# A change to a kernel

A Trainium2 kernel in raw Bass. Each change is traced through the code before it is run; then its result is given, and at the end why.

## The inputs

From the reference program:

~~~python
D_MODEL = 1024
BATCH = 1
SEQ = 128
DEPTH = 1
DEC_BATCH = 1
DEC_SEQ = 512
PAST_LEN = 128
GRID_W = 64
MLSTM_WIDTH = 1024
MLSTM_HEADS = 4
MLSTM_HEAD_DIM = MLSTM_WIDTH // MLSTM_HEADS
MLSTM_CHUNK = 64
S5_WIDTH = 512
S5_GROUP = 16
S5_GROUPS = S5_WIDTH // S5_GROUP
S5_STATE = 64
N_EXPERTS = 16
EXPERT_FF = 1536
CAPACITY_FACTOR = 2
N_DIRS = 2
N_MOD = 6
EPS = 1e-6
IN_SPLITS = [MLSTM_WIDTH, 2 * MLSTM_WIDTH, 3 * MLSTM_WIDTH, 4 * MLSTM_WIDTH,
             4 * MLSTM_WIDTH + 4 * MLSTM_HEADS,
             4 * MLSTM_WIDTH + 4 * MLSTM_HEADS + S5_WIDTH,
             4 * MLSTM_WIDTH + 4 * MLSTM_HEADS + S5_WIDTH + D_MODEL]
IN_COLS = 4 * MLSTM_WIDTH + 4 * MLSTM_HEADS + S5_WIDTH + 2 * D_MODEL
kernel_name = "hybrid_mlstm_s5_ec_diffusion_step"
~~~

The reference program's inputs, by name, type and shape:

~~~text
x_prompt: float32 [1, 128, 1024]
x_sample: float32 [1, 512, 1024]
state_mlstm_C: float32 [1, 1, 2, 4, 256, 256]
state_mlstm_n: float32 [1, 1, 2, 4, 256]
state_mlstm_m: float32 [1, 1, 2, 4]
state_s5_re: float32 [1, 1, 2, 32, 64]
state_s5_im: float32 [1, 1, 2, 32, 64]
c: float32 [1, 1024]
c_ctx: float32 [1024]
w_ada: float32 [1, 1024, 6144]
b_ada: float32 [1, 6144]
norm_mix: float32 [1, 1024]
norm_ffn: float32 [1, 1024]
w_in: float32 [1, 1024, 6672]
b_gate: float32 [1, 4, 4]
head_norm: float32 [1, 4, 256]
s5_a_re: float32 [1, 2, 32, 64]
s5_a_im: float32 [1, 2, 32, 64]
s5_log_dt: float32 [1, 2, 32]
s5_b_re: float32 [1, 32, 64, 16]
s5_b_im: float32 [1, 32, 64, 16]
s5_c_re: float32 [1, 2, 32, 16, 64]
s5_c_im: float32 [1, 2, 32, 16, 64]
s5_d: float32 [1, 512]
w_glu: float32 [1, 512, 512]
b_glu: float32 [1, 512]
w_pA: float32 [1, 1024, 1024]
w_pB: float32 [1, 512, 1024]
w_out: float32 [1, 1024, 1024]
w_router: float32 [1, 1024, 16]
b_router: float32 [1, 16]
w_e1: float32 [1, 16, 1024, 1536]
w_e3: float32 [1, 16, 1024, 1536]
w_e2: float32 [1, 16, 1536, 1024]
norm_final: float32 [1024]
~~~

## The kernel

This version passes the check below. Parts that the changes do not touch are left out, as marked.

~~~python
from contextlib import ExitStack
import numpy as np
import concourse.bass as bass
from concourse import mybir
F32 = mybir.dt.float32
F32R = mybir.dt.float32r
U32 = mybir.dt.uint32
I32 = mybir.dt.int32
ALU = mybir.AluOpType
ACT = mybir.ActivationFunctionType
AX = mybir.AxisListType
P = 128
# ... lines 13 to 18 left out
H, DH = 4, 256
# ... lines 20 to 49 left out
        self.eng, self.sem, self.n = eng, sem, 0
# ... lines 51 to 54 left out
def program(nc, ar, out):
    with ExitStack() as ctx:
# ... lines 57 to 59 left out
        def sem(name):
            if name not in sems:
                sems[name] = ctx.enter_context(nc.semaphore(name))
            return sems[name]
# ... lines 64 to 106 left out
        NU = 16
        NU_S5 = 13
        NCH = 4 * H + 2
        UNITS = 18
        def chunk_end(c):
            return UNITS * (c // 4) + ((4, 8, 13, 18)[c % 4] if c < 4 * H else (4, 6)[c - 4 * H])
# ... lines 113 to 146 left out
        landed, before, per_slot, last_in = [], [], [0] * (NSLOT + 1), [None] * (NSLOT + 1)
# ... lines 148 to 215 left out
        def act_gate(act, u, banks, stage):
            act.wait_ge(sem("gate_done"), u + 1)
            if u >= 2:
                act.wait_ge(sem(f"gate_out{u % 2}"), 16 * (u // 2))
            act.activation(stage[:, 0:LAT], PS[banks[0]][:, :], ACT.Sigmoid)
            act.activation(stage[:, LAT:TOK], PS[banks[1]][:, 0:CTX], ACT.Sigmoid).then_inc(sem("gate_sig"), 1)
        def store_gate(pool, u, stage):
            pool.wait_ge(sem("gate_sig"), u + 1)
            pool.dma_start(ar["gates"][u], stage).then_inc(sem(f"gate_out{u % 2}"), 16)
            if u % 2 and u // 2 + 2 < (NU_S5 + 1) // 2:
# ... lines 226 to 591 left out
        with ExitStack() as st:
# ... lines 593 to 627 left out
            def _(pool):
                for u in range(NU_S5):
                    store_gate(pool, u, gstage[u % 2])
            @block.tensor
            def _(pe):
                gates = iter(range(NU_S5))
# ... lines 634 to 686 left out
                def gate():
                    pe_gate(pe, next(gates), (4, 5))
# ... lines 689 to 728 left out
            def _(act):
                gates = iter(range(NU_S5))
                def gate():
                    u = next(gates)
# ... lines 733 to 835 left out
                        dve.wait_ge(sem("rows_turned"), 1)
                        c4 = PS[7][:, 0:NT * 24].rearrange("p (t x h) -> p t x h", t=NT, x=6)
                        dve.tensor_copy(colT[:, 0:4], c4[:, 0:4])
                        dve.tensor_copy(colT[:, 4, 0:2], c4[:, 4, 0:2])
                        dve.tensor_copy(colT[:, 4, 4:6], c4[:, 4, 4:6]).then_inc(sem("cols_taken"), 1)
                    dve.wait_ge(sem("lags_copied"), 4 * q + 4)
                    k0 = Kt[:, :, (L - 1) * GC:L * GC]
                    dve.tensor_tensor(k0, k0, kd[:], ALU.add).then_inc(sem("lags_ready"), 1)
                    if q + 1 < NQ:
                        coefficients_in(dve, v, q + 1)
                    dve.wait_ge(sem("v_copied"), 4 * q + 4)
                    dve.tensor_tensor(tz[:, 0], V[:, 0], Et[:, 0], ALU.mult)
                    dve.tensor_tensor(tz[:, 1], V[:, 1], Et[:, 1], ALU.mult)
                    dve.tensor_tensor(tz[:, 2], V[:, 1], Et[:, 0], ALU.mult)
                    v(dve.tensor_tensor(tz[:, 3], V[:, 0], Et[:, 1], ALU.mult))
                    dve.tensor_tensor(V[:, 0], tz[:, 0], tz[:, 1], ALU.add)
                    v(dve.tensor_tensor(V[:, 1], tz[:, 2], tz[:, 3], ALU.subtract))
                    for r in range(2):
                        v(dve.tensor_tensor_scan(Z[:, r].rearrange("p g n -> p (g n)"),
                                                 rt[:].rearrange("p g n -> p (g n)"),
                                                 V[:, r].rearrange("p g n -> p (g n)"), 0.0, ALU.mult, ALU.add))
                    dve.tensor_tensor(tz[:, 0], Z[:, 0], Et[:, 0], ALU.mult)
                    dve.tensor_tensor(tz[:, 1], Z[:, 1], Et[:, 1], ALU.mult)
                    dve.tensor_tensor(tz[:, 2], Z[:, 1], Et[:, 0], ALU.mult)
                    v(dve.tensor_tensor(tz[:, 3], Z[:, 0], Et[:, 1], ALU.mult))
                    dve.tensor_tensor(V[:, 0], tz[:, 0], tz[:, 1], ALU.subtract)
                    v(dve.tensor_tensor(V[:, 1], tz[:, 2], tz[:, 3], ALU.add))
                    dve.tensor_copy(xfin[:, :, g], V[:, :, :, NS_ - 1]).then_inc(sem("xfin_ready"), 1)
                    if q:
                        dve.wait_ge(sem("s5_y_done"), 2 * q)
                    else:
                        dve.wait_ge(sem("u_out1"), 32)
                    for r in range(2):
                        dve.tensor_copy(Xp[F, r, :, 0:JL], V[F, r, :, 0:JL])
                        dve.tensor_copy(Xp[F, r, :, JL:J], V[F, r, :, JL + 1:NS_ - 1])
                        dve.tensor_copy(Xp[B, r, :, 0:JL], V[B, r, :, 0:JL][:, :, ::-1])
                        ins = dve.tensor_copy(Xp[B, r, :, JL:J], V[B, r, :, JL + 1:NS_ - 1][:, :, ::-1])
                    ins.then_inc(sem("xp_copied"), 1)
                    dve_ada(dve, 4 + 2 * q, 7)
                    if q + 1 < NQ:
                        coefficients_out(dve, v, q + 1, 0)
                        coefficients_out(dve, v, q + 1, 1)
                dve_ada(dve, 11, 7)
        s5.close()
        haT = spare[:, 0:KD * TOK].rearrange("p (k t) -> p k t", k=KD)
        with ExitStack() as st:
            qk = sb("qk", [P, 2, 4, TOK], F32, st)
            vt = sb("vt", [P, 2, NT, DH + 1], F32, st)
            og = sb("og", [P, 2, NT, DH], F32, st)
            PW = LAT * 5 // 2 + CTX
            Pm = sb("Pm", [P, 2, PW], F32, st)
            negMd = sq
            Qs = rsb[:, 0:2 * (DH + 1)].rearrange("p (b n) -> p b n", b=2)
            nd = sb("nd", [P, 2, DH + 1], F32, st)
            rr = sb("rr", [P, 2], F32, st)
            hacc = sb("hacc", [P, NT, DH], F32, st)
            junk = sb("junk", [P, DH], F32, st)
            ssq = sb("ssq", [P, NT], F32, st)
            rs5 = sb("rs5", [P, NT], F32, st)
            C0 = sb("C0", [P, 4, DH + 1], F32, st)
            wk = sb("wk", [P, 2], F32, st)
            kw = spare[:, KD * TOK:KD * TOK + 2 * DH].rearrange("p (d n) -> p d n", d=2)
            Co = sb("Co", [P, 4, DH + 1], F32, st)
            selH = spare[0:H, KD * TOK + 2 * DH:KD * TOK + 2 * DH + H * P].rearrange("p (h n) -> p h n", h=H)
            zT = Pm[:].rearrange("p d n -> p (d n)")[:, 0:4 * TOK].rearrange("p (m t) -> p m t", m=4)
            wgl = qk[:, 1].rearrange("p m t -> p (m t)")[:, 0:4 * SW].rearrange("p (k n) -> p k n", k=4)
            sg = vt[:, 1].rearrange("p t n -> p (t n)")[:, 0:2 * TOK].rearrange("p (b t) -> p b t", b=2)
            block = st.enter_context(nc.Block())
            Cn = ar["Cn"].rearrange("d h (k p) n -> h d p k n", p=P)
            Cout = out["Cn"].rearrange("d h (k p) n -> h d p k n", p=P)
            OFF = {0: [0, 512, 896, 1152], 1: [0, 128, 384, 768]}
            @block.sync
            def _(sp):
                sp.dma_start(wgl.rearrange("p k n -> p (k n)"), ar["w_glu"]).then_inc(sem("wglu_in"), 16)
                load_weights(sp, CH_H + 2)
                for h in range(H):
                    if h:
                        load_weights(sp, CH_H + 2 * h + 3)
                        sp.wait_ge(sem("pv_done"), 10 * h)
                    for d in range(2):
# ... lines 916 to 931 stand in the diff
                    if u >= 3:
                        pe.wait_ge(sem("proj_copied"), u - 2)
                def turn_z(b):
                    if b >= 4:
                        pe.wait_ge(sem("z_in"), b - 3)
                    for i in range(4):
                        mm = pe.transpose(PS[4 + b % 4][:, i * J:(i + 1) * J],
                                          zC[:, 4 * (b % 2) + i, (b // 2) * P:(b // 2 + 1) * P], ident[0:J, 0:J])
                    mm.then_inc(sem("z_turned"), 1)
                def glu(m):
                    if m == 0:
                        pe.wait_ge(sem("wglu_in"), 16)
                        pe.wait_ge(sem("z_in"), 8)
                    if m >= 2:
                        pe.wait_ge(sem("glu_sig"), m - 1)
                    for k in range(4):
                        w = wgl[:, k, m * P:(m + 1) * P]
                        pe.matmul(PS[4 + m % 2][:, :], w, zT[:, k, 0:LAT], start=(k == 0), stop=(k == 3))
                        mm = pe.matmul(PS[6 + m % 2][:, 0:CTX], w, zT[:, k, LAT:TOK], start=(k == 0), stop=(k == 3))
                    mm.then_inc(sem("glu_done"), 1)
                def project_features(c, u):
                    pe.wait_ge(sem("w_low_ready"), c + 1)
                    high, low = chunk_high(c), chunk_low(c)
                    for m in range(high.shape[2] // P):
                        for x in range(2):
                            bank_free(u)
                            t = slice(x * TH, (x + 1) * TH)
                            n = slice(m * P, (m + 1) * P)
                            for k in range(KD):
                                pe.matmul(PS[u % 3][:, 0:TH], high[:, k, n], h_high[:, k, t], start=(k == 0), stop=False)
                                pe.matmul(PS[u % 3][:, 0:TH], high[:, k, n], h_low[:, k, t], start=False, stop=False)
                                mm = pe.matmul(PS[u % 3][:, 0:TH], low[:, k, n], h_high[:, k, t], start=False,
                                               stop=(k == 7))
                            mm.then_inc(sem("units_done"), 1)
                            u += 1
                def project_tokens(c, u):
                    pe.wait_ge(sem("w_low_ready"), c + 1)
                    high, low = chunk_high(c), chunk_low(c)
                    for t in range(NT):
                        bank_free(u)
                        tt = slice(t * P, (t + 1) * P)
                        for k in range(KD):
                            pe.matmul(PS[u % 3][:, 0:DH], h_high[:, k, tt], high[:, k, :], start=(k == 0), stop=False)
                            pe.matmul(PS[u % 3][:, 0:DH], h_high[:, k, tt], low[:, k, :], start=False, stop=False)
                            mm = pe.matmul(PS[u % 3][:, 0:DH], h_low[:, k, tt], high[:, k, :], start=False,
                                           stop=(k == 7))
                        mm.then_inc(sem("units_done"), 1)
                        u += 1
                def proj_qk(h):
                    project_features(4 * h, UNITS * h)
                    project_features(4 * h + 1, UNITS * h + 4)
                def proj_vo(h):
                    project_tokens(4 * h + 2, UNITS * h + 8)
                    project_tokens(4 * h + 3, UNITS * h + 13)
                def scores(h):
                    b = h % 2
                    if h:
                        pe.wait_ge(sem("co_ready"), 4 * h)
                        pe.wait_ge(sem("ha_ready"), 3 * h)
                    else:
                        pe.wait_ge(sem("sel_ready"), 1)
                        pe.wait_ge(sem("glu_sig"), 4)
                    for d in range(2):
                        pe.matmul(PS[3 + d][:, :], selH[:, h, :], negM[:, d, 0:LAT], start=True, stop=True)
                        mm = pe.matmul(PS[5][:, d * P:(d + 1) * P], selH[:, h, :], negM[:, d, LAT:TOK], start=True,
                                       stop=True)
                    mm.then_inc(sem("m_spread"), 1)
                    pe.wait_ge(sem("proj_copied"), UNITS * h + 8)
                    for s in range(NT):
                        if s == 4:
                            pe.wait_ge(sem("negmd_ready"), h + 1)
                        if 2 <= s < 4:
                            pe.wait_ge(sem("p_ready"), NT * h + s - 1)
                        for k in range(2):
                            if s < 4:
                                mm = pe.matmul(PS[6 + s % 2][:, :], qk[:, b, 2 + k, s * P:(s + 1) * P],
                                               qk[:, b, k, 0:LAT], start=(k == 0), stop=(k == 1))
                            else:
                                mm = pe.matmul(PS[5][:, 2 * P:3 * P], qk[:, b, 2 + k, LAT:TOK],
                                               qk[:, b, k, LAT:TOK], start=(k == 0), stop=(k == 1))
                        mm.then_inc(sem("scores_done"), 1)
                def values(h):
                    b = h % 2
                    pe.wait_ge(sem("p_ready"), NT * (h + 1))
                    pe.wait_ge(sem("proj_copied"), UNITS * h + 13)
# ... lines 1017 to 1019 left out
                    for n in range(10):
# ... lines 1021 to 1023 left out
                        if t < 4:
                            for k in range(2):
                                pe.matmul(PS[6 + d][:, 0:DH + 1], qk[:, b, k, t * P:(t + 1) * P],
# ... lines 1027 to 1038 left out
                def turn(h):
                    b = h % 2
                    pe.wait_ge(sem("proj_copied"), UNITS * (h + 1) + (16 if h + 1 < H else 4))
                    for k in range(2):
                        mm = pe.transpose(PS[0][:, k * P:(k + 1) * P], qk[:, b, 2 + k, LAT:TOK], ident)
# ... lines 1044 to 1053 left out
                    for n in range(4):
                        d, k = n // 2, n % 2
                        if n >= 2:
                            pe.wait_ge(sem("co_ready"), 4 * h + n - 1)
# ... lines 1058 to 1066 left out
                for h in range(H):
# ... lines 1068 to 1070 left out
                    else:
                        project_features(4 * H, UNITS * H)
# ... lines 1073 to 1075 left out
                    else:
                        project_features(4 * H + 1, UNITS * H + 4)
                    turn(h)
            @block.scalar
            def _(act):
# ... lines 1081 to 1095 left out
                def out_qk(h):
                    for j in range(8):
                        m, t = j // 2, slice(j % 2 * TH, (j % 2 + 1) * TH)
                        u = UNITS * h + j
                        act.wait_ge(sem("units_done"), u + 1)
                        act.activation(qk[:, h % 2, m, t], PS[u % 3][:, 0:TH], ACT.Copy,
                                       scale=DH ** -0.5 if m < 2 else 1.0).then_inc(sem("proj_copied"), 1)
                        if j % 4 == 0:
                            round_weights(4 * h + j // 4 + 1)
                def out_vo(h):
                    for j in range(2 * NT):
                        u = UNITS * h + 8 + j
                        act.wait_ge(sem("units_done"), u + 1)
                        if j < NT:
                            act.activation(vt[:, h % 2, j, 0:DH], PS[u % 3][:, 0:DH],
                                           ACT.Copy).then_inc(sem("proj_copied"), 1)
                        else:
                            act.activation(og[:, h % 2, j - NT, :], PS[u % 3][:, 0:DH],
                                           ACT.Sigmoid).then_inc(sem("proj_copied"), 1)
                        if j % NT == 0:
                            round_weights(4 * h + j // NT + 3)
                def out_gate(first, last):
                    for j in range(first, last):
                        u = UNITS * H + j
                        act.wait_ge(sem("units_done"), u + 1)
                        act.activation(qk[:, 0, j // 2, j % 2 * TH:(j % 2 + 1) * TH], PS[u % 3][:, 0:TH],
                                       ACT.Sigmoid).then_inc(sem("proj_copied"), 1)
# ... lines 1123 to 1154 left out
                def finish(h):
# ... lines 1156 to 1162 left out
                    if h:
                        act.wait_ge(sem("c_out"), 32 * h)
                    for n in range(4):
                        act.wait_ge(sem("c_done"), 4 * h + n + 1)
                        act.activation(Co[:, n, :], PS[6 + n % 2][:, 0:DH + 1], ACT.Copy).then_inc(sem("co_ready"), 1)
                act.wait_ge(sem("gate_out0"), 16 * 7)
                act.wait_ge(sem("gate_out1"), 16 * 6)
# ... lines 1170 to 1193 left out
            def _(dve):
# ... lines 1195 to 1219 left out
                def combine(h):
                    for n in range(10):
# ... lines 1222 to 1238 left out
                        dve.wait_ge(sem("proj_copied"), UNITS * h + 13 + t + 1)
# ... lines 1240 to 1245 left out
                    for t in range(NT):
                        ins = dve.tensor_scalar(hacc[:, t, :], hacc[:, t, :], rs5[:, t:t + 1], None, ALU.mult)
                    ins.then_inc(sem("hn_ready"), 1)
                    if h + 1 < H:
                        split_weights(4 * h + 7)
                        split_weights(4 * h + 8)
                    dve.wait_ge(sem("k_turned"), h + 1)
                    for d in range(2):
                        ins = dve.tensor_scalar(kw[:, d, :], PS[0][:, 0:2 * P], wk[:, d:d + 1], None, ALU.mult)
                    ins.then_inc(sem("kw_ready"), 1)
                for b in range(8):
                    dve.wait_ge(sem("z_turned"), b + 1)
                    dst = zT[:, b // 2, :].rearrange("p (j i) -> p i j", i=L)[:, 4 * (b % 2):4 * (b % 2) + 4, :]
                    dve.tensor_copy(dst, PS[4 + b % 4][:, 0:4 * J].rearrange("p (i j) -> p i j", i=4)
                                    ).then_inc(sem("z_in"), 1)
                for k in range(KD):
                    dve.wait_ge(sem("h_high_ready"), k + 1)
                    dve.tensor_tensor(h_low[:, k, :], hT[:, k, :], h_high[:, k, :].bitcast(F32),
                                      ALU.subtract).then_inc(sem("h_low_ready"), 1)
                split_weights(0)
                dve.wait_ge(sem("gelu"), 4)
                for m in range(4):
                    dve.wait_ge(sem("glu_sig"), m + 1)
                    dve.tensor_tensor(hbT[:, m, :], hbT[:, m, :], sg[:, m % 2, :], ALU.mult).then_inc(sem("hb_ready"), 1)
                dve.wait_ge(sem("hb_ready"), 4)
                dve.tensor_copy(selH[:], bc(ident[0:H, 0:H].unsqueeze(2), [H, H, P])).then_inc(sem("sel_ready"), 1)
                dve.memset(vt[:, :, :, DH:DH + 1], 1.0).then_inc(sem("ones_set"), 1)
                for c in range(1, 5):
                    split_weights(c)
                for h in range(H):
                    weigh(h)
                    for c in range(4 * h + 5, min(4 * h + 7, NCH)):
                        split_weights(c)
                    combine(h)
                    finish(h)
        moe_pieces = []
        for e in range(E + 1):
            for name in ("w1", "w3"):
                moe_pieces += [(name, e, c) for c in range(4) if e < E]
            moe_pieces += [("w2", e - 1, c) for c in range(4) if e]
        piece_at = {x: n for n, x in enumerate(moe_pieces)}
        flat = place[:].rearrange("p x n -> p (x n)")
        SLOTS = (12288, 15360, 8192, 0, 4096)
        ring_tail = []
        def ring(n):
            s = n % NR
            if s < len(SLOTS):
                return flat[:, SLOTS[s]:SLOTS[s] + PIECE]
            return ring_tail[0][:, s - len(SLOTS), :]
        def parts_before(s):
            return 16 * L if s < NQ else 0
        def pieces_of(s):
            return (len(moe_pieces) - s + NR - 1) // NR
        def load_piece(sp, n):
            name, e, c = moe_pieces[n]
            sp.dma_start(ring(n), ar["w_e" + name[1]][e, c]).then_inc(sem(f"part_in{n % NR}"), 16)
        with ExitStack() as st:
            mg = sb("mg", [P, KD, TOK], F32, st)
            sg = hT[:].rearrange("p (m j) t -> p m j t", m=2)
            tm = sb("tm", [P, 2, TH], F32, st)
            tmp = sb("tmp6", [P, TOK], F32, st)
            AHEAD, RING = 2, 3
            a_h = sb("a_h", [P, RING, TOK], F32R, st)
            a_l = sb("a_l", [P, RING, TOK], F32R, st)
            w_h = sb("w_h", [P, RING, 512], F32R, st)
            w_l = sb("w_l", [P, RING, 512], F32R, st)
            def operands(n):
                kind, m, k = steps[n]
                act_of = {"A": haT, "B": hbT, "O": mg}[kind]
                c = CH_O + m if kind == "O" else CH_M + m
                if kind in "AB":
                    return act_of[:, k, :], c, wslot_AB(c, kind)[:, k, :], 256, 0 if kind == "A" else 2
                return act_of[:, k, :], c, wslot(c)[:, k, :], 512, 0
            def after_step(n, kinds, leave):
                if n >= AHEAD:
                    kind, m, k = steps[n - AHEAD]
                    if kind in kinds and ends[kind + str(m)] == n - AHEAD + 1:
                        leave(kind, m)
            block = st.enter_context(nc.Block())
            @block.sync
            def _(sp):
                sp.dma_start(wr[:].rearrange("p k e -> p (k e)"), ar["w_router"]).then_inc(sem("wr_in"), 16)
                for x in range(2):
                    sp.wait_ge(sem(f"gate_out{x}"), 16 * NU // 2)
                def load_sigmoids(m):
                    sp.dma_start(sg[:, m % 2], ar["gates"][4 * m:4 * m + 4].rearrange("j p t -> p j t")
                                 ).then_inc(sem(f"sg_in{m % 2}"), 16)
                for m in range(2):
                    load_sigmoids(m)
                sp.dma_start(xT[:], ar["xpos"]).then_inc(sem("xpos_in"), 16)
                for m in range(2, 4):
                    sp.wait_ge(sem("branch_used"), 8 * (m - 1))
                    load_sigmoids(m)
                    load_weights(sp, CH_M + m + 2)
                load_weights(sp, len(plan))
                sp.wait_ge(sem("parts_ready"), ends["B3"])
                for n in range(3):
                    load_piece(sp, n)
                sp.wait_ge(sem("parts_ready"), ends["O0"])
                load_piece(sp, 3)
                sp.wait_ge(sem("parts_ready"), ends["O1"])
                load_piece(sp, 4)
            @block.tensor
            def _(pe):
                for n, (kind, m, k) in enumerate(steps):
                    _, _, _, width, j0 = operands(n)
                    pe.wait_ge(sem("parts_ready"), n + 1)
                    for j in range(width // P):
                        for x in range(2):
                            bank = 2 * (j0 + j) + x
                            if k == 0:
                                if kind == "O" and m:
                                    pe.wait_ge(sem("x2_ready"), j + 1)
                                elif m or kind == "O":
                                    pe.wait_ge(sem("branch_used"), 8 * (3 if kind == "O" else m - 1) + bank + 1)
                            for i, (wp, ap) in enumerate(((w_h, a_h), (w_h, a_l), (w_l, a_h))):
                                mm = pe.matmul(PS[bank][:, 0:TH], wp[:, n % RING, j * P:(j + 1) * P],
                                               ap[:, n % RING, x * TH:(x + 1) * TH], start=(k == 0 and i == 0),
                                               stop=(i == 2 and n + 1 == ends[kind + str(m)]))
                    mm.then_inc(sem("step_done"), 1)
                pe.wait_ge(sem("x2_ready"), 5)
                pe_mean_square(pe, 1)
                pe.wait_ge(sem("wr_in"), 16)
                for k in range(KD):
                    pe.wait_ge(sem("modulated"), 8 + k + 1)
                    pe.matmul(PS[2][0:E, :], wr[:, k, :], hT[:, k, 0:LAT], start=(k == 0), stop=(k == 7))
                    mm = pe.matmul(PS[3][0:E, 0:CTX], wr[:, k, :], hT[:, k, LAT:TOK], start=(k == 0), stop=(k == 7))
                mm.then_inc(sem("logits_done"), 1)
            @block.scalar
            def _(act):
                for n, (kind, m, k) in enumerate(steps):
                    a_raw, c, w_raw, width, _ = operands(n)
                    have_weights(act, c)
                    if kind == "O":
                        act.wait_ge(sem("mg_ready"), k // 2 + 1)
                    if n >= RING:
                        act.wait_ge(sem("step_done"), n - RING + 1)
                    act.activation(a_h[:, n % RING, :], a_raw, ACT.Copy)
                    act.activation(w_h[:, n % RING, 0:width], w_raw, ACT.Copy).then_inc(sem("high_ready"), 1)
                for k in range(KD):
                    act.wait_ge(sem("x2_ready"), k + 1)
                    act_square(act, 1, k)
                act_rms(act, 1, tmp)
                act_modulate(act, 1, hT)
            @block.vector
            def _(dve):
                v = chain(dve, "dve")
                def leave(kind, m):
                    dve.wait_ge(sem("step_done"), ends[kind + str(m)])
                    if kind == "A":
                        dve.wait_ge(sem(f"sg_in{m % 2}"), 16 * (m // 2 + 1))
                        for b in range(4):
                            t = slice((b % 2) * TH, (b % 2 + 1) * TH)
                            dve.tensor_tensor(mg[:, 2 * m + b // 2, t], sg[:, m % 2, b // 2, t], PS[b][:, 0:TH],
                                              ALU.mult).then_inc(sem("branch_used"), 1)
                    elif kind == "B":
                        for b in range(4):
                            t = slice((b % 2) * TH, (b % 2 + 1) * TH)
                            dve.wait_ge(sem("order_dve"), v.n)
                            dve.tensor_tensor(tm[:, b % 2, :], sg[:, m % 2, 2 + b // 2, t], PS[4 + b][:, 0:TH],
                                              ALU.mult).then_inc(sem("branch_used"), 1)
                            dve.wait_ge(sem("branch_used"), 8 * m + 4 + b + 1)
                            x = mg[:, 2 * m + b // 2, t]
                            ins = dve.tensor_tensor(x, x, tm[:, b % 2, :], ALU.add)
                            if b == 3:
                                ins.then_inc(sem("mg_ready"), 1)
                                dve.wait_ge(sem("mg_ready"), m + 1)
# ... lines 1413 to 1657 left out
                                    mm = pe.matmul(PS[y_bank(e) + j // 2][TJ * g:TJ * g + TJ, 256 * (j % 2):256 * (j % 2) + 256],
                                                   hidT[:, e % 2, j, TJ * (3 * c + b):TJ * (3 * c + b) + TJ],
                                                   w[:, b, 256 * g:256 * g + 256],
                                                   start=(c == 0 and b == 0 and j != 1), stop=(c == 3 and b == 2),
                                                   skip_group_check=True)
                        mm.then_inc(sem("piece_used"), 1)
                for e in range(E):
                    pe.wait_ge(sem("x_turned"), e + 1)
                    if e:
                        pe.wait_ge(sem("silu_ready"), e)
                    up("w1", e, 0)
                    if e:
                        pe.wait_ge(sem("hid_ready"), e)
                    up("w3", e, 3)
                    if e:
                        down(e - 1)
                down(E - 1)
            @block.scalar
            def _(act):
                for e in range(E):
                    act.wait_ge(sem("piece_used"), piece_at["w1", e, 3] + 1)
                    if e:
                        act.wait_ge(sem("hid_ready"), e)
                    for j in range(NJ):
                        ins = act.activation(sl[:, j, :], PS[j][:, 0:FC], ACT.Silu)
                    ins.then_inc(sem("silu_ready"), 1)
            @block.vector
            def _(dve):
                def take_y(e):
                    dve.wait_ge(sem("piece_used"), piece_at["w2", e, 3] + 1)
                    if e >= 2:
                        dve.wait_ge(sem(f"y_out{e % 2}"), 16 * (e // 2))
                    for j in range(NJ):
                        n = min(TJ, CAP - TJ * j)
                        for g in range(NG):
                            ins = dve.scalar_tensor_tensor(
                                ys[TJ * j:TJ * j + n, e % 2, 256 * g:256 * g + 256],
                                PS[y_bank(e) + j // 2][TJ * g:TJ * g + n, 256 * (j % 2):256 * (j % 2) + 256],
                                gvr[TJ * g:TJ * g + n, j, e:e + 1], gate2[TJ * g:TJ * g + n, j // 2, :],
                                ALU.mult, ALU.mult)
                    ins.then_inc(sem("y_ready"), 1)
                def turn_x(e):
                    dve.wait_ge(sem(f"xe_in{e % 2}"), 16 * NJ * (e // 2 + 1))
                    if e >= 2:
                        dve.wait_ge(sem("piece_used"), piece_at["w3", e - 2, 3] + 1)
                    dve.transpose(x[:, e % 2].rearrange("p j k c -> p (j k c)"),
                                  xe[:, e % 2].rearrange("p j d -> p (j d)")).then_inc(sem("x_turned"), 1)
                turn_x(0)
                dve.wait_ge(sem("gate2_ready"), 1)
                for e in range(E):
                    if e + 1 < E:
                        turn_x(e + 1)
                    dve.wait_ge(sem("silu_ready"), e + 1)
                    dve.wait_ge(sem("piece_used"), piece_at["w3", e, 3] + 1)
                    if e:
                        dve.wait_ge(sem("hidT_ready"), e)
                    for j in range(NJ):
                        ins = dve.tensor_tensor(hid[:, j, :], sl[:, j, :], PS[3 + j][:, 0:FC], ALU.mult)
                    ins.then_inc(sem("hid_ready"), 1)
                    dve.wait_ge(sem("hid_ready"), e + 1)
                    if e >= 2:
                        dve.wait_ge(sem("piece_used"), piece_at["w2", e - 2, 3] + 1)
                    dve.transpose(hidT[:, e % 2].rearrange("p j f -> p (j f)"), hid.rearrange("p j f -> p (j f)")
                                  ).then_inc(sem("hidT_ready"), 1)
                    if e:
                        take_y(e - 1)
                take_y(E - 1)
        moe.close()
        with ExitStack() as st:
            mt = sb("mt", [P, NT, D], F32, st)
            y = sb("y", [P, NT, D], F32, st)
            junk = sb("junk9", [P, D], F32, st)
            ss = sb("ss", [P, NT], F32, st)
            rs = sb("rs", [P, NT], F32, st)
            block = st.enter_context(nc.Block())
            @block.sync
            def _(sp):
                for t in range(NT):
                    sp.dma_start(mt[:, t, :], ar["moe"][t * P:(t + 1) * P, :]).then_inc(sem(f"part_in{t}"), 16)
                for t in range(NT):
                    sp.wait_ge(sem("y_done"), t + 1)
                    sp.dma_start(out["y"][t * P:(t + 1) * P, :], y[:, t, :]).then_inc(sem("out_done"), 16)
                sp.wait_ge(sem("out_done"), 16 * NT)
                sp.wait_ge(sem("c_out"), 32 * H)
            @block.scalar
            def _(act):
                def root(t):
                    act.wait_ge(sem("ms_inverse"), t + 1)
                    act.activation(rs[:, t:t + 1], ss[:, t:t + 1], ACT.Sqrt).then_inc(sem("rms_row"), 1)
                for t in range(NT):
                    act.wait_ge(sem(f"part_in{t}"), parts_before(t) + 16 * pieces_of(t) + 16)
                    if t:
                        act.wait_ge(sem("row_square"), t)
                    act.activation(junk[:], mt[:, t, :], ACT.Square, accum_out=ss[:, t:t + 1]
                                   ).then_inc(sem("row_square"), 1)
                    if t:
                        root(t - 1)
                root(NT - 1)
            @block.vector
            def _(dve):
                v = chain(dve, "dve")
                def finish(t):
                    dve.wait_ge(sem("rms_row"), t + 1)
                    dve.scalar_tensor_tensor(y[:, t, :], mt[:, t, :], rs[:, t:t + 1], nfin, ALU.mult,
                                             ALU.mult).then_inc(sem("y_done"), 1)
                dve.wait_ge(sem("nfin_in"), 16)
                for t in range(NT):
                    dve.wait_ge(sem("row_square"), t + 1)
                    v(dve.tensor_scalar(ss[:, t:t + 1], ss[:, t:t + 1], 1.0 / D, EPS, ALU.mult, ALU.add))
                    dve.reciprocal(ss[:, t:t + 1], ss[:, t:t + 1]).then_inc(sem("ms_inverse"), 1)
                    if t:
                        finish(t - 1)
                finish(NT - 1)
def _positions():
    q = D // 4
    n = np.arange(LAT)
    r, c = (n // 64).astype(np.float32), (n % 64).astype(np.float32)
    fr = (1.0 / (np.float32(10000.0) ** (np.arange(q, dtype=np.float32) / np.float32(q)))).astype(np.float32)
    er, ec = r[:, None] * fr, c[:, None] * fr
    return np.concatenate([np.sin(er), np.cos(er), np.sin(ec), np.cos(ec)], -1).astype(np.float32)
def _feature_major(a):
    return np.ascontiguousarray(np.asarray(a).reshape(a.shape[0], -1, P).transpose(2, 1, 0))
def _rows_of(w):
    return np.ascontiguousarray(w.reshape(-1, P, w.shape[1]).transpose(1, 0, 2)).reshape(P, -1)
def kernel(**inputs):
    import concourse.bacc as bacc
    from concourse.bass_utils import run_bass_kernel_spmd
    i = {k: np.asarray(v) for k, v in inputs.items()}
    col = lambda a, n: np.asarray(a).reshape(n, P).T
    both = lambda a: np.concatenate([a, a], 0)
    dirp = lambda a: np.asarray(a).reshape(2, GN, SP_).transpose(0, 2, 1).reshape(P, GN)
    c2 = np.stack([i["c"][0], i["c_ctx"]])
    arrays = {}
    arrays["par"] = np.concatenate([
        _feature_major(c2).reshape(P, 16), col(i["b_ada"][0], 48), col(i["norm_mix"][0], 8), col(i["norm_ffn"][0], 8),
        col(i["norm_final"], 8), col(i["head_norm"][0].reshape(-1), 8), col(i["b_glu"][0], 4),
        np.broadcast_to(i["b_router"][0][None], (P, E))], 1)
    arrays["consts"] = np.stack([np.eye(P), np.where(np.arange(P)[None] >= np.arange(P)[:, None], 0, -1e30),
                                 np.where(np.arange(P)[None] <= np.arange(P)[:, None], 0, -1e30)],
                                1).astype(np.float32)
    arrays["xT"] = _feature_major(np.concatenate([i["x_sample"][0], i["x_prompt"][0]], 0))
    at = _feature_major(_positions())
    arrays["pos"] = np.concatenate([at[:, 0:4, ::GRID_W].reshape(P, -1), at[:, 4:8, 0:GRID_W].reshape(P, -1)], 1)
    arrays["gbias"] = i["b_gate"][0].reshape(4 * H, 1)
    arrays["gpar"] = np.concatenate([i["b_gate"][0].T, i["state_mlstm_m"][0, 0].T], 1)
    ldt = np.repeat(i["s5_log_dt"][0], SP_, 0).reshape(P, GN)
    arrays["s5p"] = np.stack([dirp(i["s5_a_re"][0]), dirp(i["s5_a_im"][0]), ldt,
                              dirp(i["state_s5_re"][0, 0]), dirp(i["state_s5_im"][0, 0])], 1)
    arrays["s5bc"] = np.stack(
        [both(i[n][0].transpose(1, 0, 2)) for n in ("s5_b_re", "s5_b_im")]
        + [i[n][0].transpose(0, 3, 1, 2).reshape(P, GN, GC) for n in ("s5_c_re", "s5_c_im")], 1)
    arrays["s5d"] = i["s5_d"][0].reshape(GN, GC).T
    arrays["Cn"] = np.concatenate([i["state_mlstm_C"][0, 0], i["state_mlstm_n"][0, 0][..., None]], -1)
    w_in, w_out, w_pA, w_pB = i["w_in"][0], i["w_out"][0], i["w_pA"][0], i["w_pB"][0]
    arrays["w_ada"] = np.stack([_rows_of(i["w_ada"][0][:, 512 * c:512 * c + 512]) for c in [0, 2, 1, 3] + list(range(4, 12))])
    arrays["w_u"] = _rows_of(w_in[:, C_U:C_U + SW])
    arrays["w_g"] = _rows_of(np.pad(w_in[:, C_G:C_G + 16], ((0, 0), (0, 16))))
    side = lambda a, b, n, m: np.concatenate([w_in[:, a + n * m:a + n * m + n], w_in[:, b + n * m:b + n * m + n]], 1)
    arrays["w_qk"] = np.stack([_rows_of(side(C_Q, C_K, DH, h)) for h in range(H)])
    arrays["w_vo"] = np.stack([_rows_of(side(C_V, C_O, DH, h)) for h in range(H)])
    arrays["w_gate"] = np.stack([_rows_of(w_in[:, c + 256 * m:c + 256 * m + 256]) for m in range(4)
                                 for c in (C_GA, C_GB)])
    arrays["w_gtail"] = _rows_of(np.concatenate([w_in[:, C_GA + 896:C_GA + 1024], w_in[:, C_GB + 768:C_GB + 1024]], 1))
    arrays["w_pAB"] = np.stack([np.concatenate([_rows_of(w[:, c:c + 256]) for w in (w_pA, w_pB)], 1)
                                for c in range(0, D, 256)])
    arrays["w_out"] = np.stack([_rows_of(w_out[:, c:c + 512]) for c in range(0, D, 512)])
    arrays["w_glu"] = _rows_of(i["w_glu"][0])
# ... lines 1825 to 1831 left out
    ar = {k: nc.dram_tensor(k + "_dram", a.shape, mybir.dt.from_np(a.dtype), kind="ExternalInput").ap()
          for k, a in arrays.items()}
    ar["moe"] = nc.dram_tensor("moe_dram", (TOK, D), F32, kind="Internal").ap()
    ar["xpos"] = nc.dram_tensor("xpos_dram", (P, KD, TOK), F32, kind="Internal").ap()
    ar["gates"] = nc.dram_tensor("gates_dram", (16, P, TOK), F32, kind="Internal").ap()
    ar["u"] = nc.dram_tensor("u_dram", (SW, TOK), F32, kind="Internal").ap()
    ar["h2"] = nc.dram_tensor("h2_dram", (TOK, D), F32, kind="Internal").ap()
# ... lines 1839 to 1848 left out
~~~

## The check

Each version is built for the chip and then run in the instruction-level simulator with its race detector on. The run must end, and the outputs must be finite and agree with the reference within bounds. A version can fail by a data race, a semaphore race, a deadlock, NaN or inf, wrong values, a read of memory that it has not written, or a refusal by the build. The simulator fills memory that was never written with NaN and refuses most reads of bytes that still belong to an earlier tile.

## Change 1, to the kernel above

~~~diff
--- before.py
+++ after.py
@@ -916,16 +916,21 @@
                         sp.dma_start(C0[:, 2 * d:2 * d + 2, :], Cn[h, d]).then_inc(sem("c0_in"), 16)
                     load_weights(sp, CH_H + 2 * h + 4)
                 load_weights(sp, CH_M + NSLOT)
+                sp.wait_ge(sem("proj_copied"), UNITS * H + 2 * (NU - NU_S5))
+                sp.dma_start(ar["gates"][NU - 1], qk[:, 0, NU - 1 - NU_S5, :]
+                             ).then_inc(sem(f"gate_out{(NU - 1) % 2}"), 16)
+                sp.wait_ge(sem("co_ready"), 4 * H)
+                for d in range(2):
+                    sp.dma_start(Cout[H - 1, d], Co[:, 2 * d:2 * d + 2, :]).then_inc(sem("c_out"), 16)
             @block.gpsimd
             def _(pool):
-                for h in range(H):
+                for h in range(H - 1):
                     pool.wait_ge(sem("co_ready"), 4 * (h + 1))
                     for d in range(2):
                         pool.dma_start(Cout[h, d], Co[:, 2 * d:2 * d + 2, :]).then_inc(sem("c_out"), 16)
-                    if h == H - 2:
-                        for u in range(NU_S5, NU):
-                            pool.wait_ge(sem("proj_copied"), UNITS * H + 2 * (u - NU_S5) + 2)
-                            pool.dma_start(ar["gates"][u], qk[:, 0, u - NU_S5, :]).then_inc(sem(f"gate_out{u % 2}"), 16)
+                for u in range(NU_S5, NU - 1):
+                    pool.wait_ge(sem("proj_copied"), UNITS * H + 2 * (u - NU_S5) + 2)
+                    pool.dma_start(ar["gates"][u], qk[:, 0, u - NU_S5, :]).then_inc(sem(f"gate_out{u % 2}"), 16)
             @block.tensor
             def _(pe):
                 def bank_free(u):
~~~

### Trace

1. The single hunk, in order.
- Sync gains a wait on `proj_copied` at `UNITS * H + 2 * (NU - NU_S5)`, then a DMA `ar["gates"][15] <- qk[:, 0, 2, :]` that adds 16 to `gate_out1`.
- Sync gains a wait on `co_ready` at `4 * H`, then two DMAs `Cout[3, d] <- Co[:, 2d:2d+2, :]`, each adding 16 to `c_out`.
- The gpsimd head loop runs h = 0..2 instead of 0..3.
- The gpsimd gate stores leave the `if h == H - 2` branch and run u = 13, 14 instead of 13, 14, 15.

2. Numbers: H = 4, UNITS = 18, NU = 16, NU_S5 = 13. The old gpsimd waits were 72 + 2(u − 13) + 2, that is 74, 76 and 78 for u = 13, 14, 15. The new sync wait is 72 + 6 = 78, and the source index is 16 − 1 − 13 = 2. Both equal the old values for u = 15. `chunk_end(17)` = 18·4 + 6 = 78 agrees with this total.

3. Is `qk[:, 0, 2, :]` written before sync reads it? `out_gate` writes `qk[:, 0, j // 2, j % 2 * TH:...]` for u = 72 + j and increments `proj_copied` on the activation. Row 2 comes from j = 4 and 5, whose increments bring the count to 77 and 78. All printed increments of `proj_copied` come from ScalarE activations, so 78 covers both halves. The calls to `out_gate` are left out; its printed body closes the question.

4. The gpsimd order. With h running to H − 2 = 2, the old branch ran after the stores of head 2. The new loop ends at h = 2 and the gate stores follow. The remaining sequence is the old one without u = 15 and without head 3: wait `co_ready` 4, 8, 12 with two stores each, then wait 74, store, wait 76, store. The removed waits, 78 and `co_ready` 16, reappear on sync.

5. Is `Co` ready for the head 3 store? ScalarE's `finish(h)` writes `Co[:, n, :]` and adds 1 to `co_ready` per n, four per head. The count 16 is reached on the completion of n = 3 of head 3. `sp.wait_ge(sem("co_ready"), 4 * H)` is the old gpsimd wait for h = 3. No later head rewrites `Co`.

6. Counts on `c_out`. Gpsimd adds 32 per head: 32, 64, 96. ScalarE waits `32 * h` before it overwrites `Co`: 32, 64, 96 for h = 1, 2, 3. Could a sync increment meet one of these waits? Sync issues only after `co_ready` 16, and ScalarE makes increments 13..16 only after `act.wait_ge(sem("c_out"), 32 * h)` passes at 96. So the sync DMAs start with `c_out` at 96 and all gpsimd stores landed. The final `sp.wait_ge(sem("c_out"), 32 * H)` needs 128 = 96 + 32, the full sum.

7. Counts on `gate_out1`. In the S5 block, odd u = 1..11 give 6·16 = 96, matching `act.wait_ge(sem("gate_out1"), 16 * 6)`. Even u = 0..12 give 112 on `gate_out0`. Now u = 13 (gpsimd) and u = 15 (sync) add 16 each to `gate_out1`, and u = 14 adds 16 to `gate_out0`. Both end at 128. The next block waits `16 * NU // 2` = 256 // 2 = 128 on each, so the totals agree.

8. Two DMAs in flight on `gate_out1` from two queues: can a wait be met by the wrong increments? The Trainium skill, "DMA: Bandwidth & Descriptors", warns that with two DMAs on one semaphore a partial count can be filled by the later one. The printed waits are 96 and 128. ScalarE passes the wait at 96 at the head of its stream, after the function definitions and before the head loop, and both new increments follow `proj_copied` ≥ 74 from ScalarE. The wait at 128 is the full sum, reachable only when both DMAs have landed. No wait stands at 112.

9. Operands on the new queue. `qk`, `Co` and `gates_dram` are F32, so the gate store needs no cast. The declaration of `out["Cn"]` is left out; sync already loads `Cn[h, d]` through the same rearrange into `C0`, shaped `[P, 2, 257]`. Both transfers are plain SBUF to DRAM copies over 128 partitions with a contiguous last dimension. Descriptor counts are 16 data runs per engine at most for `Cout`, far below 65,535.

10. One semaphore fed by both descriptor paths. `c_out` and `gate_out1` were incremented only by gpsimd (SWDGE) DMAs and now also by sync (HWDGE) DMAs. The same page asks for a dedicated semaphore that is 0 at first DMA use. Both start at 0 and still count only DMA completions in multiples of 16. It also states that on HWDGE the sequencer posts 16 − k at once; with 128 partitions outermost k = 16, and steps 6 and 8 wait only for full sums. Whether the build or the simulator refuses a semaphore shared by an SWDGE and an HWDGE queue, the Trainium skill does not say. This question stays open.

11. Deadlock on sync? The new waits come after `load_weights(sp, CH_M + NSLOT)`, at the end of the stream, so no load in this block is held behind them. In the other direction: can the new stores be needed by something that sync waited for earlier? The body of `load_weights` is left out. `c_out` at 128 is awaited only in the last block, and `gate_out1` at 128 only in the next block by sync itself. Nothing in this block waits on these increments, so no cycle forms. PE reaches units 76, 77 through `project_features(4 * H + 1, ...)` at h = 3, independent of the stores.

12. Overwrites of the sources after the block. `qk` and `Co` are freed with `st`, and the next block allocates `mg`, `a_h`, `w_h` and others. The printed next block waits on `gate_out` only on sync and does not wait on `c_out`. The head 3 store of `Co` is the last DMA in flight. What a `Block` exit drains, and where `sb` places the new tiles, are left out. Previously this store was on the gpsimd queue; now it is on the sync queue. The printed lines show no overlap of `Co` with an early writer.

13. DRAM side. `ar["gates"][15]` is read by `load_sigmoids(3)`, rows 12..15, after sync waits for 128 on both `gate_out` semaphores. `Cout[3, d]` is disjoint from heads 0..2 and is awaited at the end.

14. Weighing. Indices, wait values and totals match the old code, and no fault follows from the printed lines. Two risks remain open. First ranks a refusal of semaphores shared between the gpsimd and sync queues (step 10), which would strike on every schedule if such a rule exists. Second ranks a race at the block exit (step 12). The riskiest new access is the sync read of `Co`, closed by `sp.wait_ge(sem("co_ready"), 4 * H)`. The forecast is a pass, with modest confidence.

Verdict before the run: it passes the check (chance of passing: 57 in 100).

### Result

The version failed with a semaphore race.

~~~text
SemaphoreRace: SP (I-2413) increments semaphore 159:gate_out1 from 112 to 128 and is not ordered after Pool (I-5990)'s wait for it >= 112, which can be met by Pool (I-2429) (incremented it to 112) and also by this update: on hardware the wait may pass after either.
~~~

## Trying a fix

The message gives SP's increment of `gate_out1` from 112 to 128, which is the u = 15 store that the change moved to sync. It also gives a Pool wait for at least 112 on that semaphore. Pool (I-2429) is the u = 13 store: the six odd S5 stores leave 96, so it makes 112. No printed line holds that Pool wait; it is likely one for Pool's own last DMA on `gate_out1`. Sync waits only for `proj_copied` at 78, a ScalarE count, so its DMA is ordered neither after the Pool wait nor after the u = 13 increment. A repair can supply one of these orders. A sync wait for 112 supplies the second and keeps the totals. `c_out` needs none: `co_ready` 16 follows ScalarE's wait at 96.

~~~diff
--- before.py
+++ after.py
@@ -918,4 +918,5 @@
                 load_weights(sp, CH_M + NSLOT)
                 sp.wait_ge(sem("proj_copied"), UNITS * H + 2 * (NU - NU_S5))
+                sp.wait_ge(sem(f"gate_out{(NU - 1) % 2}"), 16 * (NU // 2 - 1))
                 sp.dma_start(ar["gates"][NU - 1], qk[:, 0, NU - 1 - NU_S5, :]
                              ).then_inc(sem(f"gate_out{(NU - 1) % 2}"), 16)
~~~

The new wait stands at 16 * 7 = 112, which only the u = 13 store can complete, because sync's own increment comes later. The increment to 128 then follows every increment that Pool's wait counts. Pool reaches u = 13 after `co_ready` 12 and `proj_copied` 74, neither of which needs these sync stores, so no cycle forms. Totals stay at 128. The remaining risk is a similar report on `c_out`, which the order through ScalarE's wait at 96 should prevent. Chance of passing: 88 in 100.

The patched version stopped with an error in the simulator.

~~~text
RuntimeError: Attempt to update semaphore #159 gate_out1 but it's being used by a software dma
~~~

### A second try, on top of the first

The race report no longer shows, but the first patch kept the deeper slip: one semaphore counted for both DMA paths. The new message refuses an update of `gate_out1` because a software DMA uses it. Gpsimd stores u = 13 through `gate_out1`, then sync's store of u = 15 updates the same semaphore. The change made the same mix on `c_out`, where gpsimd stores heads 0 to 2 and sync stores head 3. A repair can give sync's three stores a semaphore that only sync's DMAs raise, and recount every wait. `out_done` serves: its printed wait at `16 * NT` equals the y stores alone, so it is likely unused before. Sync then waits for 3 * 16 = 48 in the next block and `16 * (NT + 3)` at the end. Gpsimd leaves 112 on `gate_out1`, 128 on `gate_out0` and 96 on `c_out`.

~~~diff
--- before.py
+++ after.py
@@ -918,10 +918,9 @@
                 load_weights(sp, CH_M + NSLOT)
                 sp.wait_ge(sem("proj_copied"), UNITS * H + 2 * (NU - NU_S5))
-                sp.wait_ge(sem(f"gate_out{(NU - 1) % 2}"), 16 * (NU // 2 - 1))
                 sp.dma_start(ar["gates"][NU - 1], qk[:, 0, NU - 1 - NU_S5, :]
-                             ).then_inc(sem(f"gate_out{(NU - 1) % 2}"), 16)
+                             ).then_inc(sem("out_done"), 16)
                 sp.wait_ge(sem("co_ready"), 4 * H)
                 for d in range(2):
-                    sp.dma_start(Cout[H - 1, d], Co[:, 2 * d:2 * d + 2, :]).then_inc(sem("c_out"), 16)
+                    sp.dma_start(Cout[H - 1, d], Co[:, 2 * d:2 * d + 2, :]).then_inc(sem("out_done"), 16)
             @block.gpsimd
             def _(pool):
@@ -1333,5 +1332,6 @@
                 sp.dma_start(wr[:].rearrange("p k e -> p (k e)"), ar["w_router"]).then_inc(sem("wr_in"), 16)
                 for x in range(2):
-                    sp.wait_ge(sem(f"gate_out{x}"), 16 * NU // 2)
+                    sp.wait_ge(sem(f"gate_out{x}"), 16 * (NU // 2 - x))
+                sp.wait_ge(sem("out_done"), 16 * 3)
                 def load_sigmoids(m):
                     sp.dma_start(sg[:, m % 2], ar["gates"][4 * m:4 * m + 4].rearrange("j p t -> p j t")
@@ -1744,6 +1744,6 @@
                     sp.wait_ge(sem("y_done"), t + 1)
                     sp.dma_start(out["y"][t * P:(t + 1) * P, :], y[:, t, :]).then_inc(sem("out_done"), 16)
-                sp.wait_ge(sem("out_done"), 16 * NT)
-                sp.wait_ge(sem("c_out"), 32 * H)
+                sp.wait_ge(sem("out_done"), 16 * (NT + 3))
+                sp.wait_ge(sem("c_out"), 32 * (H - 1))
             @block.scalar
             def _(act):
~~~

Each of the three semaphores now counts one DMA path, so the refusal and the Pool race both lose their ground. The wait at 48 is the full sum of sync's three stores, and the y stores that raise `out_done` further follow it on sync. It also holds `load_sigmoids(3)` behind row 15. The remaining risks are a left-out use of `out_done`, `gate_out1` or `c_out`, and a reuse of `Co` at the block exit that the two earlier failures hid. Chance of passing: 84 in 100.

The patched version passed the check.

The run confirms that the check accepts these patches together; no run tested the `c_out` hunks alone, and the patched version was not run on a chip. It cures the race and the refusal, but the wait at 48 also holds the sigmoid loads behind both head 3 `Cout` stores, an overlap given up. Pool's wait and `out_done` being unused were guesses.

## Why change 1 failed

Two rules decide the case. The first comes from the race detector: an increment that a wait for at least a count did not count, but that could also meet it, is safe only when it is ordered after that wait, or after the increments that the wait counted. The wait on `proj_copied` orders sync's store after ScalarE, and after neither of these. Before the change Pool alone fed `gate_out1`.

The second comes from the simulator, in the first try's run: a semaphore that a software DMA uses may not be updated by sync's store. Order cannot meet this rule; sync's stores need a semaphore apart from gpsimd's. Before the change both late gate stores on this semaphore, and all `Cout` stores, went through gpsimd. `c_out` carried the same mix, though no run reported it.

The Trainium skill, "DMA: Bandwidth & Descriptors", measures such early passes on trn2 when two in-flight DMAs share a semaphore. What the Pool wait guards is not printed, so harm on a chip is unsettled (not run).

The trace in hindsight. Step 8 asked the right question, then closed it with "No wait stands at 112." That held only for printed waits; that the wait is not printed is no fault of the trace. The unchecked assumption was that the printed list was complete, although large ranges were left out. The printed code did show two unordered stores from different queues on `gate_out1`: Pool's after `proj_copied` ≥ 74, sync's after ≥ 78, with nothing between the queues. Any wait at 112 that sync's store is not ordered after is therefore ambiguous, so the step should have stayed open.

Step 10 left open whether a semaphore shared by both DMA paths would be refused, and step 14 ranked that first. The first try's run showed that refusal, so the concern was right, although change 1 itself was stopped by the race. An open question ranked first weighed against a forecast of a pass. Step 10's remark that only full sums are awaited is false for `gate_out1`.

Step 8's list of printed waits, 96 and 128, is also incomplete: `act_gate` waits `16 * (u // 2)`, which is 16 to 80 on `gate_out1` in the S5 block; these come before both stores and do no harm. The counts in steps 2 to 7 recount correctly. Step 12's block-exit risk was not reported; the patched version keeps those stores on sync and waits for them there before the sigmoid loads.

To carry over. When a DMA moves to another queue but keeps its semaphore, check two things. If the move is between gpsimd and sync and other DMAs on that semaphore stay behind, software and hardware DMAs would share it, which the simulator refuses, so give the moved DMA a semaphore apart from theirs and recount the waits. If both queues' DMAs can be in flight together, any wait above the count reached before either was issued and below the full total, one at a single queue's own total included, can pass on the wrong DMA.
